# A change to a kernel

A Trainium2 kernel in raw Bass. Each change is traced through the code before it is run; then its result is given, and at the end why.

## The inputs

From the reference program:

~~~python
D_MODEL = 1024
BATCH = 1
SEQ = 1024
DEPTH = 2
ROPE_THETA = 10000.0
NORM_EPS = 1e-6
Q_BLOCK = 128
DIFF_HEADS = 4
DIFF_HEAD_DIM = 64
DIFF_QK_WIDTH = DIFF_HEADS * 2 * DIFF_HEAD_DIM
DIFF_WIDTH = DIFF_HEADS * 2 * DIFF_HEAD_DIM
DIFF_SUBLN_EPS = 1e-5
MLA_HEADS = 4
MLA_NOPE_DIM = 64
MLA_ROPE_DIM = 32
MLA_V_DIM = 64
MLA_Q_RANK = 256
MLA_KV_RANK = 128
MLA_WIDTH = MLA_HEADS * MLA_V_DIM
RET_HEADS = 4
RET_QK_DIM = 64
RET_V_DIM = 64
RET_CHUNK = 128
RET_QK_WIDTH = RET_HEADS * RET_QK_DIM
RET_WIDTH = RET_HEADS * RET_V_DIM
RET_GN_EPS = 1e-6
MIX_WIDTH = DIFF_WIDTH + MLA_WIDTH + RET_WIDTH
IN_SIZES = (DIFF_QK_WIDTH, DIFF_QK_WIDTH, DIFF_WIDTH,
            MLA_Q_RANK, MLA_KV_RANK, MLA_ROPE_DIM,
            RET_QK_WIDTH, RET_QK_WIDTH, RET_WIDTH, RET_WIDTH)
IN_COLS = sum(IN_SIZES)
FFN_HIDDEN = -(-8 * D_MODEL // (3 * 256)) * 256
kernel_name = "hybrid_diff_mla_retention_block"
_drawn_inputs = setup_inputs
def setup_inputs(seed: int = 0) -> dict:
    key = jax.random.key(seed)
    ks = jax.random.split(key, 24)
    f32 = jnp.float32
    L = DEPTH
    def dense(k, shape, fan_in):
        return jax.random.normal(k, shape, f32) * (fan_in ** -0.5)
    def gain(k, shape):
        return 1.0 + 0.01 * jax.random.normal(k, shape, f32)
    x = jax.random.normal(ks[0], (BATCH, SEQ, D_MODEL), f32)
    positions = (jnp.arange(SEQ, dtype=jnp.int32)[None, :]
                 + jax.random.randint(ks[1], (BATCH, 1), 0, 1024, dtype=jnp.int32))
    return {
        "x": x,
        "positions": positions,
        "attn_norm": gain(ks[2], (L, D_MODEL)),
        "w_in": dense(ks[3], (L, D_MODEL, IN_COLS), D_MODEL),
        "diff_lam_q1": 0.1 * jax.random.normal(ks[4], (L, DIFF_HEAD_DIM), f32),
        "diff_lam_k1": 0.1 * jax.random.normal(ks[5], (L, DIFF_HEAD_DIM), f32),
        "diff_lam_q2": 0.1 * jax.random.normal(ks[6], (L, DIFF_HEAD_DIM), f32),
        "diff_lam_k2": 0.1 * jax.random.normal(ks[7], (L, DIFF_HEAD_DIM), f32),
        "diff_subln": gain(ks[8], (L, 2 * DIFF_HEAD_DIM)),
        "mla_q_norm": gain(ks[9], (L, MLA_Q_RANK)),
        "mla_w_uq": dense(ks[10], (L, MLA_Q_RANK, MLA_HEADS * (MLA_NOPE_DIM + MLA_ROPE_DIM)), MLA_Q_RANK),
        "mla_kv_norm": gain(ks[11], (L, MLA_KV_RANK)),
        "mla_w_ukv": dense(ks[12], (L, MLA_KV_RANK, MLA_HEADS * (MLA_NOPE_DIM + MLA_V_DIM)), MLA_KV_RANK),
        "ret_gn_w": gain(ks[13], (L, RET_WIDTH)),
        "ret_gn_b": 0.01 * jax.random.normal(ks[14], (L, RET_WIDTH), f32),
        "w_out": dense(ks[15], (L, MIX_WIDTH, D_MODEL), MIX_WIDTH),
        "ffn_norm": gain(ks[16], (L, D_MODEL)),
        "w_gate": dense(ks[17], (L, D_MODEL, FFN_HIDDEN), D_MODEL),
        "w_up": dense(ks[18], (L, D_MODEL, FFN_HIDDEN), D_MODEL),
        "w_down": dense(ks[19], (L, FFN_HIDDEN, D_MODEL), FFN_HIDDEN),
        "final_norm": gain(ks[20], (D_MODEL,)),
    }
def setup_inputs(seed=0):
    import zlib
    import numpy as np
    out = dict(_drawn_inputs(seed))
    spreads = {}
    factors = {'attn_norm': 3.706,
     'diff_subln': 7.842,
     'mla_q_norm': 8.0,
     'mla_kv_norm': 8.0,
     'ret_gn_w': 8.0,
     'ret_gn_b': 8.0,
     'ffn_norm': 6.233,
     'final_norm': 5.914}
    for name, (base, spread) in spreads.items():
        noise = np.random.default_rng([zlib.crc32(name.encode()), seed]).standard_normal(out[name].shape)
        drawn = base * np.exp(spread * noise) if base else spread * noise
        out[name] = jnp.asarray(drawn.astype(out[name].dtype))
    for name, factor in factors.items():
        out[name] = (out[name] * factor).astype(out[name].dtype)
    return out
~~~

## The kernel

This version passes the check below. Parts that the changes do not touch are left out, as marked.

~~~python
import math
from contextlib import ExitStack
import numpy as np
import concourse.bass as bass
from concourse import mybir
F32 = mybir.dt.float32
F32R = mybir.dt.float32r
I32 = mybir.dt.int32
ALU = mybir.AluOpType
ACT = mybir.ActivationFunctionType
AX_X = mybir.AxisListType.X
P = 128
DEPTH = 2
SEQ = 1024
D = 1024
T = SEQ // P
# ... lines 17 to 22 left out
RET_HEADS, RET_DIM = 4, 64
RET_PAIRS = RET_HEADS // 2
FFN = 2816
HALF = FFN // 2
PAIRS = HALF // P
KH = KD // 2
# ... lines 29 to 35 left out
MIX_RET = DIFF_W + MLA_HEADS * MLA_V
# ... lines 37 to 48 left out
RING = 2 * KD + 4 * (T + PT_RINGS) + (T + 4 * (2 * T + PT_RINGS)) + 2 * T + 2 * KD + NORM2_RINGS
# ... lines 50 to 59 left out
    ring, after = 2 * KD, {}
# ... lines 61 to 78 left out
PER = dict(
# ... lines 80 to 82 left out
    z_done=Z_UNITS, z_free=Z_UNITS, rope_ab=6 * T, rope_sum=6 * T, v_hi=6 * T,
    s_done=2 * DIFF_HEADS * T + MLA_HEADS * T, s_max=2 * DIFF_HEADS * T + MLA_HEADS * T,
    s_exp=2 * DIFF_HEADS * T + MLA_HEADS * T,
    inv_sum=ATT_UNITS, lam_ratio=DIFF_HEADS * T, p_ready=DIFF_HEADS * T, pv_done=ATT_UNITS, o_free=ATT_UNITS,
    o_sq=DIFF_HEADS * T, o_ms=3 * DIFF_HEADS * T, o_rr=DIFF_HEADS * T, o_out=ATT_UNITS,
# ... lines 88 to 96 stand in the diff
    gu=7 * 2 * PAIRS,
    u_s1=2 * PAIRS, u_s2=2 * PAIRS, u_s3=2 * PAIRS, u_g0=2 * PAIRS, u_u1=2 * PAIRS, u_u0=2 * PAIRS, u_c=2 * PAIRS, u_g1=2 * PAIRS,
    a_0=2 * PAIRS, a_1=2 * PAIRS, a_sum=4 * PAIRS, a_out=16 * 7 * PAIRS,
# ... lines 100 to 112 left out
def gu_order(first):
    return GU_FIRST if first else GU_ORDER
def gu_count(p, g, m, first=False):
# ... lines 116 to 139 left out
def hybrid_block_kernel(nc, x, positions, attn_norm, w_in, diff_lam_q1, diff_lam_k1, diff_lam_q2, diff_lam_k2,
# ... lines 141 to 149 left out
    KB = 1024
    HT, WSLOT, XREG, EREG, MREG, CREG = 0, 64 * KB, 128 * KB, 160 * KB, 176 * KB, 200 * KB
    def sb(name, shape, dt, at):
        return nc.alloc_sbuf_tensor_at(name, shape, dt, offset=base + at)
# ... lines 154 to 169 left out
    X = sb("X", [P, T, D], F32, XREG)
# ... lines 171 to 201 left out
    mq_a = [sb(f"mq_a{i}", [P, MLA_HEADS, 2, 16], F32, EREG + 5120 + 1024 * i) for i in range(2)]
    mq_b = [sb(f"mq_b{i}", [P, MLA_HEADS, 2, 16], F32, EREG + 5632 + 1024 * i) for i in range(2)]
# ... lines 204 to 207 left out
    rt_hi = [sb(f"rt_hi{i}", [P, 2, P], F32R, HT + (56 + i) * KB) for i in range(3)]
    rt_lo = [sb(f"rt_lo{i}", [P, 2, P], F32R, HT + (59 + i) * KB) for i in range(3)]
    rk_hi = [sb(f"rk_hi{i}", [P, P], F32R, EREG + 10 * KB + 512 * i) for i in range(2)]
    rk_lo = [sb(f"rk_lo{i}", [P, P], F32R, EREG + 11 * KB + 512 * i) for i in range(2)]
    rv = [sb(f"rv{i}", [P, 2, 2, RET_DIM], F32R, HT + (24 + i) * KB) for i in range(5)]
    r_z = [sb(f"r_z{n}", [P, 4 * P], F32, slots[1] + (16 + 2 * n) * KB if n < T else
              slots[1] + (12 + 2 * (n - T)) * KB if n < T + 2 else MREG + (2 * (n - T - 3) if n > T + 2 else 10) * KB)
           for n in range(2 * T)]
    r_ab = (sb("r_a", [P, 4, 2, 32], F32, slots[1] + 8 * KB + 512), sb("r_b", [P, 4, 2, 32], F32, slots[1] + 9 * KB + 512))
    r_rot = [z[:, 0:2 * P].rearrange("p (v d) -> p v d", v=4) for z in r_z]
    r_at = sb("r_at", [P, 2 * P], F32, EREG + 4 * KB)
# ... lines 219 to 225 stand in the diff
    row_square = sb("row_square", [P, D], F32, MREG + 16 * KB)
    def h_part(name, at):
# ... lines 228 to 232 left out
    first, second = slice(0, 512), slice(512, SEQ)
    low, high = slice(0, KH), slice(KH, KD)
    def h_quarter(k, n):
        return ht_hi[:, k, n], ht_lo[:, k, n], ht_lo_raw[:, k, n]
    HX = {1: h_quarter(low, first), 2: h_quarter(high, first), 3: h_quarter(high, second), 5: h_quarter(low, second),
# ... lines 238 to 284 left out
    def small(*shape):
        size = int(np.prod(shape))
        taken[0] += size
        cols = stats[:, taken[0] - size:taken[0]]
        if len(shape) == 1:
            return cols
        names = "abc"[:len(shape)]
        return cols.rearrange(f"p ({' '.join(names)}) -> p {' '.join(names)}", **dict(zip(names, shape)))
    xz = small(2, 4)
# ... lines 294 to 298 left out
    q_gain = small(2)
    kv_gain = small(1)
    lam_sum = small(2)
    lam_exp = small(2)
    neg_lam = small(1)
    row_ss = small(T)
    row_ms = small(T)
    row_rstd = small(T)
    neg_max = small(2, 2)
    exp_sum = small(2, 2)
    inv_sum = small(4, 2)
    ratio = small(2)
    o_ss = small(2)
    o_ms = small(2)
    o_rs = small(2)
    o_rr = small(2)
# ... lines 315 to 325 stand in the diff
    lam_vec = sb("lam_vec", [P, 4, DIFF_DIM], F32, MREG + 20 * KB)
    lam_prod = sb("lam_prod", [P, DIFF_DIM], F32, MREG + 21 * KB)
    ctx = ExitStack()
    with ctx:
        ctx.enter_context(nc.allow_non_contiguous_dma(reason="columns of gains and positions, a few KB"))
        banks = ctx.enter_context(nc.psum_tensor("banks", [P, 8, 512], F32))
        S = {name: ctx.enter_context(nc.semaphore(name)) for name in PER}
        S |= {name: ctx.enter_context(nc.semaphore(name)) for name in
              ("passed", "const_in", "x_in0", "x_in1", "pos_in", "tab_dve", "tab_act", "ident_ok", "half_ok", "final_in", "f_sq", "f_ms", "f_rstd", "f_scaled", "y_pool", "y_dve",
                 "y_out0", "y_out1", "y_out2", "y_out3")}
        SCORE = [banks[:, 0:2, :].rearrange("p b n -> p (b n)"), banks[:, 2:4, :].rearrange("p b n -> p (b n)")]
        Z_BANK, O_BANK = 4, 7
        def z_bank(u):
            return O_BANK if u < T and u % 2 else Z_BANK
# ... lines 340 to 345 stand in the diff
            return T - 1 - unit % T
        DIFF_UNITS = DIFF_HEADS * T
# ... lines 348 to 351 left out
        RET_UNITS = RET_PAIRS * T
        ret_unit_at = {(7 if n < T else 13) + n: n for n in range(RET_UNITS)}
        ROUND_RET = (0, 16)
        RET_STEPS = range(RET_UNITS + 8)
        ROUND_OUT = {0: 2, 2: 3}
        MIXED_BLOCKS = [(half, k) for half in range(2) for k in range(KD - 2)]
        RET_BASE = RING - NORM2_RINGS - 2 * KD - RET_UNITS
        RET_TR_BANK, MIXED_BANK = TR_BANKS
        def out_bank(t):
            return banks[:, Z_BANK if t == 0 else t % 4, :]
# ... lines 362 to 371 left out
        def _(sp):
            sp.dma_start(consts[:], const_dram).then_inc(S["const_in"], 16)
            sp.dma_start(ident[:], const_dram[:, C_IDENT:C_IDENT + P]).then_inc(S["const_in"], 16)
            sp.dma_start(xz[:], const_dram[:, C_XZ:C_XZ + 8]).then_inc(S["const_in"], 16)
# ... lines 376 to 452 left out
                sp.sem_inc(S["passed"], 1)
                load_out(1)
                sp.wait_ge(S["x_saved"], L * PER["x_saved"] + 16)
                sp.sem_inc(S["passed"], 1)
# ... lines 457 to 478 left out
                sp.sem_inc(S["passed"], 1)
# ... lines 480 to 509 left out
                sp.sem_inc(S["passed"], 1)
# ... lines 511 to 525 left out
                        sp.sem_inc(S["passed"], 1)
# ... lines 527 to 547 left out
        def _(pe):
# ... lines 549 to 551 left out
            def products(bank, pairs, first=True, last=True, resumes=False):
                mm = None
                for i, (lhsT, rhs) in enumerate(pairs):
                    mm = pe.matmul(bank, lhsT, rhs, start=first and i == 0, stop=last and i == len(pairs) - 1,
                                   skip_group_check=resumes)
                return mm
            def split(a, b):
                return [(a[0], b[0]), (a[0], b[1]), (a[1], b[0])]
            with pe.Fori(0, DEPTH) as L:
# ... lines 561 to 714 left out
                def mla_scores(a):
# ... lines 716 to 720 left out
                    for c in range(0, (t + 1) * P, 512):
                        n = min(512, (t + 1) * P - c)
                        products(SCORE[j % 2][:, c:c + n],
                                 split((mq_hi[:, tokens(t)], mq_lo[:, tokens(t)]), (mk_hi[:, c:c + n], mk_lo[:, c:c + n])),
                                 last=c + n != (t + 1) * P)
# ... lines 726 to 732 left out
                def mla_output(a):
# ... lines 734 to 740 left out
                    for kb in range(t + 1):
                        mm = pe.matmul(banks[:, O_BANK, 0:2 * P], m_v[:, kb, h].rearrange("p c d -> p (c d)"),
# ... lines 743 to 827 left out
                def fill(u, i, bank):
                    if first_products_at(u):
                        first_product(u, i)
                    else:
                        keep_clock(1, bank)
                def ret_inner(u, p, t):
                    n = p * T + t
                    pe.wait_ge(S["tr_free"], L * PER["tr_free"] + ret_ready[n])
                    if n >= 1:
                        pe.wait_ge(S["r_at"], L * PER["r_at"] + n)
                    hi, lo = rt_hi[n % 3], rt_lo[n % 3]
                    fill(u, 0, RET_INNER[0])
                    for j in range(2):
                        at_ = slice(64 * j, 64 * j + 64)
                        mm = products(banks[:, RET_INNER[j], 0:P], split((hi[at_, 1, :], lo[at_, 1, :]), (hi[at_, 0, :], lo[at_, 0, :])))
                    mm.then_inc(S["ri_done"], 1)
                    if t < T - 1:
                        n_s = p * (T - 1) + t
                        pe.wait_ge(S["r_kzhi"], L * PER["r_kzhi"] + n + 1)
                        pe.wait_ge(S["r_kzlo"], L * PER["r_kzlo"] + n + 1)
                        pe.wait_ge(S["r_vlo"], L * PER["r_vlo"] + n + 1)
                        if n_s >= 1:
                            pe.wait_ge(S["r_st"], L * PER["r_st"] + n_s)
                        fill(u, 1, RET_STATE)
                        products(banks[:, RET_STATE, 0:P], split((rk_hi[n % 2][:], rk_lo[n % 2][:]), (rv[n % 5][:, :, 0, :], rv[n % 5][:, :, 1, :])))\
                            .then_inc(S["rs_done"], 1)
                def ret_output(u, p, t):
                    n = p * T + t
# ... lines 856 to 877 stand in the diff
                            split((ht_hi[:, k, tokens(t)], ht_lo[:, k, tokens(t)]), (w_o[c][0][:, k, :], w_o[c][1][:, k, :]))]
                def first_blocks(t):
                    if t == 1:
                        pe.wait_ge(S["r_at"], L * PER["r_at"] + 2 * T)
                    if t == 4:
                        pe.wait_ge(S["tr_free"], L * PER["tr_free"] + mixed_ring[0])
                    products(out_bank(t), out_pairs(0, t, range(KD - 2)))
# ... lines 885 to 887 left out
                for u in RET_STEPS:
                    if u < RET_UNITS:
# ... lines 890 to 892 left out
                    if 0 <= u - 1 < RET_UNITS:
# ... lines 894 to 898 left out
                    if u == RET_UNITS + 1:
                        first_blocks(1)
# ... lines 901 to 907 stand in the diff
                    pe.wait_ge(S["r_mx"], L * PER["r_mx"] + T // 2 + 2 * half + 2)
                    transpose_rows(mixed_rows[:, 4 * half:4 * half + 4, :], "mix_in", 16, range(KD - 2, KD), n_banks=2)
# ... lines 910 to 913 left out
                for q in range(2 * T):
# ... lines 915 to 917 left out
                    if q <= 4:
                        products(out_bank(q), out_pairs(c, t, range(KD - 2, KD)), first=False, resumes=True).then_inc(S["out_done"], 1)
                    else:
# ... lines 921 to 924 left out
                        products(out_bank(q), out_pairs(c, t, range(KD))).then_inc(S["out_done"], 1)
# ... lines 926 to 936 left out
                def gate_up(g, has_before):
                    for m in range(2):
                        order = gu_order(not has_before and m == 0)
                        for i, p in enumerate(order):
# ... lines 941 to 943 left out
                            if has_before:
                                last = {1: "u_g0", 6: "u_s3", 5: "u_c", 4: "u_u0"}.get(p)
# ... lines 946 to 976 left out
                for i in range(DN_STEPS):
# ... lines 978 to 990 left out
                    for j in range(4):
                        mm = products(banks[:, (4 if p in (6, 7, 4) else 0) + j, :],
                                      split((a[0][:, tokens(j)], a[1][:, tokens(j)]), (b[0], b[1])),
                                      first=k == 0 and p not in (2, 7, 3), last=k == PAIRS - 1, resumes=p in (2, 7, 3))
                    mm.then_inc(S["d_step"], 1)
        @block.scalar
        def _(act):
# ... lines 998 to 1004 left out
            with act.Fori(0, DEPTH) as L:
# ... lines 1006 to 1020 left out
                def high_rows(half, gain, blocks=range(KD), ring_banks=NORM_BANKS):
                    for k in blocks:
                        r = round_ring()
                        act.activation(ht_hi[:, k, tokens(4 * half, 4)], banks[:, ring_banks[r % len(ring_banks)], :], ACT.Copy,
                                       scale=gain[:, k:k + 1] if gain is not None else 1.0).then_inc(S["tr_hi"], 1)
# ... lines 1026 to 1065 left out
                def exponentials(j, dst, a, m, t):
                    act.wait_ge(S["s_max"], L * PER["s_max"] + j + 1)
                    act.activation(dst, SCORE[j % 2][:, 0:(t + 1) * P], ACT.Exp, bias=neg_max[:, a % 2, m:m + 1],
                                   accum_out=exp_sum[:, a % 2, m:m + 1]).then_inc(S["s_exp"], 1)
# ... lines 1070 to 1077 left out
                def diff_square(a):
# ... lines 1079 to 1083 left out
                    act.activation(square_out[:], d_sum[a % 2][:], ACT.Square, scale=inv_sum[:, a % 4, 0:1],
                                   accum_out=o_ss[:, a % 2:a % 2 + 1]).then_inc(S["o_sq"], 1)
# ... lines 1086 to 1091 left out
                def mla_squares(u):
# ... lines 1093 to 1097 left out
                    act.activation(m_square[:, 0:KV_RANK], m_z[:, u, Q_RANK:Q_RANK + KV_RANK], ACT.Square,
                                   accum_out=m_ss[:, 1, u:u + 1]).then_inc(S["m_sq"], 1)
# ... lines 1100 to 1155 left out
                def ret_gate_and_v(n):
                    if n >= 5:
                        act.wait_ge(S["ro_done"], L * PER["ro_done"] + n - 4)
                    act.wait_ge(S["rope_ab"], L * PER["rope_ab"] + ROPE_RET + n + 1)
                    act.activation(rv[n % 5][:, :, 0, :], r_z[n][:, 2 * P:3 * P].rearrange("p (j d) -> p j d", j=2), ACT.Copy).then_inc(S["v_hi"], 1)
                    act.activation(r_z[n][:, 3 * P:4 * P], r_z[n][:, 3 * P:4 * P], ACT.Silu).then_inc(S["r_gate"], 1)
                def ret_high_k(n):
                    act.wait_ge(S["rope_sum"], L * PER["rope_sum"] + ROPE_RET + n + 1)
                    if n >= 2:
                        act.wait_ge(S["ri_done"], L * PER["ri_done"] + n - 1)
                        if rs_count(n - 1):
                            act.wait_ge(S["rs_done"], L * PER["rs_done"] + rs_count(n - 1))
                    act.activation(rk_hi[n % 2][:], r_rot[n][:, 2:4, :].rearrange("p a d -> p (a d)"), ACT.Copy)\
                        .then_inc(S["r_kzhi"], 1)
                def rs_count(n):
                    return n - n // T
                def ret_high(n):
                    round_ring()
                    if n >= 3:
                        act.wait_ge(S["ro_done"], L * PER["ro_done"] + n - 2)
                    act.activation(rt_hi[n % 3][:].rearrange("p b n -> p (b n)"), banks[:, RET_TR_BANK, 0:2 * P], ACT.Copy)\
                        .then_inc(S["tr_hi"], 1)
                def ret_inner(n):
                    act.wait_ge(S["r_at"], L * PER["r_at"] + n + 1)
                    if n >= 2:
                        act.wait_ge(S["ro_done"], L * PER["ro_done"] + n - 1)
                    act.activation(r_at_hi[n % 2][:], r_at[:], ACT.Copy).then_inc(S["r_athi"], 1)
                    if n % T < T - 1:
# ... lines 1184 to 1204 stand in the diff
                    if a % T == 0:
                        ret_take_z(a)
                    if 0 <= a < MLA_UNITS:
# ... lines 1208 to 1216 left out
                            weights(CH_RET + p, [a - ROUND_RET[p]])
                    if a > MLA_UNITS:
                        n = a - MLA_UNITS - 1
                        ret_gate_and_v(n)
                        weights(CH_OUT, [n])
                for u in RET_STEPS:
                    if u < RET_UNITS:
                        ret_high(u)
# ... lines 1225 to 1232 stand in the diff
                        weights(CH_OUT, [ROUND_OUT[u]])
                    for half, k in mixed_blocks(u):
                        round_ring()
                        act.activation(ht_hi[:, k, tokens(4 * half, 4)], banks[:, MIXED_BANK, :], ACT.Copy).then_inc(S["tr_hi"], 1)
                for half in range(2):
                    high_rows(half, None, range(KD - 2, KD), TR_BANKS)
                weights(CH_OUT + 1)
                def gu_high(m, g, names):
                    for name in names:
# ... lines 1242 to 1246 left out
                        act.activation(fw[m][name][0][:], fw[m][name][2][:], ACT.Copy).then_inc(S["f_hi"], 1)
                def evict_rows(dst, blocks, n=512):
                    for k in blocks:
                        r = round_ring()
                        st = act.activation(dst[:, k % KH, 0:n], banks[:, NORM_BANKS[r % 4], 0:n], ACT.Copy, scale=ffn_gain[:, k:k + 1])
                        st.then_inc(S["tr_free"], 1)
                def h_high(p, src, cols=slice(0, 512)):
                    act.activation(HX[p][0][:, :, cols], src[:, :, cols], ACT.Copy).then_inc(S["h_hi"], 1)
# ... lines 1255 to 1266 left out
                def evict_last_tile():
                    evict_rows(HX[3][2], range(KH, KD), 3 * P)
                    r = round_ring()
                    for k in range(KH):
                        st = act.activation(f12[:, k, late], banks[:, NORM_BANKS[r % 4], tokens(k)], ACT.Copy, scale=ffn_gain[:, k:k + 1])
# ... lines 1272 to 1357 left out
        def _(dve):
# ... lines 1359 to 1385 left out
            with dve.Fori(0, DEPTH) as L:
# ... lines 1387 to 1397 left out
                def low_rows(half, gain, blocks=range(KD), ring_banks=NORM_BANKS):
                    for k in blocks:
                        r = low_ring()
                        at_ = tokens(4 * half, 4)
                        bank = banks[:, ring_banks[r % len(ring_banks)], :]
                        hi = ht_hi[:, k, at_].bitcast(F32)
                        if gain is None:
                            lo = dve.tensor_tensor(ht_lo[:, k, at_], bank, hi, ALU.subtract)
                        else:
                            lo = dve.scalar_tensor_tensor(ht_lo[:, k, at_], bank, gain[:, k:k + 1], hi, ALU.mult, ALU.subtract)
# ... lines 1408 to 1486 left out
                def mla_latents(half):
                    units = slice(4 * half, 4 * half + 4)
# ... lines 1489 to 1551 left out
                def mla_back(a):
                    if 0 <= a < MLA_UNITS:
# ... lines 1554 to 1556 left out
                        dve.tensor_reduce(m_sum[a % 2][:], banks[:, TR_BANKS[(ring[0] - 1) % 2], 0:P].rearrange("p (c d) -> p d c", c=2), AX_X, ALU.add)\
# ... lines 1558 to 1567 left out
                        mla_low(u - 4)
                def ret_rotate(n):
                    dve.wait_ge(S["z_free"], L * PER["z_free"] + Z_RET + n + 1)
# ... lines 1571 to 1577 stand in the diff
                    dve.tensor_tensor(rv[n % 5][:, :, 1, :], r_z[n][:, 2 * P:3 * P].rearrange("p (j d) -> p j d", j=2),
                                      rv[n % 5][:, :, 0, :].bitcast(F32), ALU.subtract).then_inc(S["r_vlo"], 1)
                def rs_count(n):
                    return n - n // T
                def ret_low(n):
                    low_ring()
                    dve.tensor_tensor(rt_lo[n % 3][:].rearrange("p b n -> p (b n)"), banks[:, RET_TR_BANK, 0:2 * P],
                                      rt_hi[n % 3][:].rearrange("p b n -> p (b n)").bitcast(F32), ALU.subtract).then_inc(S["tr_free"], 1)
                def ret_inner(n):
# ... lines 1587 to 1589 left out
                    dve.wait_ge(S["ri_done"], L * PER["ri_done"] + n + 1)
                    if n >= 1:
                        dve.wait_ge(S["r_atlo"], L * PER["r_atlo"] + n)
                    dve.tensor_tensor(r_at[:].rearrange("p (j n) -> p j n", j=2), banks[:, 0:2, 0:P], causal[:].unsqueeze(1).to_broadcast([P, 2, P]), ALU.mult).then_inc(S["r_at"], 1)
                    if n % T < T - 1:
# ... lines 1595 to 1598 left out
                            dve.wait_ge(S["r_stlo"], L * PER["r_stlo"] + i)
                        if n % T == 0:
                            st = dve.tensor_copy(r_st[:], banks[:, RET_STATE, 0:P])
# ... lines 1602 to 1625 stand in the diff
                        i = rs_count(n)
# ... lines 1627 to 1638 stand in the diff
                        negated_max(2 * DIFF_UNITS + a, a, 0, tile_of(a))
                    if a - 2 in ret_unit_at:
                        ret_rotate(ret_unit_at[a - 2])
# ... lines 1642 to 1646 left out
                    if a + T < MLA_UNITS:
                        mla_low(a + T)
                    mla_sum(a - 1)
# ... lines 1650 to 1665 stand in the diff
                        ret_state_low(u - 1)
                    for half, k in mixed_blocks(u):
                        low_ring()
                        at_ = tokens(4 * half, 4)
                        dve.tensor_tensor(ht_lo[:, k, at_], banks[:, MIXED_BANK, :], ht_hi[:, k, at_].bitcast(F32), ALU.subtract)\
                            .then_inc(S["tr_free"], 1)
                def gu_sums(m, g, has_before):
# ... lines 1673 to 1677 left out
                    dve.tensor_tensor(s1, fw_a21[m][:], a22, ALU.add).then_inc(S["f_sum"], 1)
# ... lines 1679 to 1689 left out
                for q in range(2 * T):
# ... lines 1691 to 1695 left out
                    dve.tensor_tensor(X[:, t, cols], X[:, t, cols], out_bank(q), ALU.add).then_inc(S["out_add"], 1)
# ... lines 1697 to 1712 left out
                def sums_of_halves():
# ... lines 1714 to 1718 left out
                    for k in range(KH):
                        st = dve.tensor_scalar(f22[:, k, late], banks[:, NORM_BANKS[(RING - 1) % 4], tokens(k)], ffn_gain[:, KH + k:KH + k + 1],
# ... lines 1721 to 1857 left out
        def _(pool):
            pool.memset(minus_half, -0.5).then_inc(S["half_ok"], 1)
            pool.wait_ge(S["half_ok"], 1)
            def inverse_root(out_, in_):
                return pool.tensor_tensor(out_, in_, minus_half[:, 0:in_.shape[1]], ALU.pow)
            with pool.Fori(0, DEPTH) as L:
# ... lines 1864 to 1871 left out
                        pool.sem_inc(S["passed"], 1)
# ... lines 1873 to 1875 left out
                def weights(chunk, parts=range(PARTS)):
# ... lines 1877 to 1884 left out
                    for i in parts:
                        pool.wait_ge(S["w_hi"], L * PER["w_hi"] + PARTS * chunk + i + 1)
                        k = slice(i * step, (i + 1) * step)
                        st = pool.tensor_tensor(w[1][:, k, :], w[2][:, k, :], w[0][:, k, :].bitcast(F32), ALU.subtract)
# ... lines 1889 to 1907 left out
                    pool.sem_inc(S["passed"], 1)
# ... lines 1909 to 1919 left out
                def mla_roots(half):
                    units = slice(4 * half, 4 * half + 4)
                    pool.wait_ge(S["m_sq"], L * PER["m_sq"] + 4 * half + 4)
                    pool.sem_inc(S["passed"], 1)
# ... lines 1924 to 1953 left out
                        pool.sem_inc(S["passed"], 1)
# ... lines 1955 to 1967 left out
                for step in range(MLA_UNITS + 3):
                    a = step - 3
                    if step - 2 in ret_unit_at:
                        n = ret_unit_at[step - 2]
                        pool.wait_ge(S["rope_ab"], L * PER["rope_ab"] + ROPE_RET + n + 1)
                        pool.tensor_tensor(r_rot[n], r_ab[0][:].rearrange("p v s d -> p v (s d)"),
                                           r_ab[1][:].rearrange("p v s d -> p v (s d)"), ALU.add).then_inc(S["rope_sum"], 1)
                    if a >= 0:
# ... lines 1976 to 1978 left out
                        pool.tensor_tensor(m_mx[a % 2][:], m_sum[a % 2][:], inv_sum[:, a % 4, 0:1].to_broadcast([P, MLA_V]), ALU.mult)\
# ... lines 1980 to 1985 left out
                def ret_low_k(n):
                    b = n % 2
                    pool.wait_ge(S["r_kzhi"], L * PER["r_kzhi"] + n + 1)
                    pool.tensor_tensor(rk_lo[b][:], r_rot[n][:, 2:4, :].rearrange("p a d -> p (a d)"), rk_hi[b][:].bitcast(F32), ALU.subtract)\
                        .then_inc(S["r_kzlo"], 1)
                def ret_inner(n):
# ... lines 1992 to 2009 stand in the diff
                        pool.wait_ge(S["ret_in"], L * PER["ret_in"] + PER["ret_in"])
                    pool.tensor_tensor(r_norm[b][:], r_norm[b][:], w, ALU.mult).then_inc(S["r_gw"], 1)
                    pool.wait_ge(S["r_gw"], L * PER["r_gw"] + m + 1)
                    pool.tensor_tensor(r_norm[b][:], r_norm[b][:], bias, ALU.add).then_inc(S["r_gb"], 1)
                    pool.wait_ge(S["r_gate"], L * PER["r_gate"] + 2 * m + 2)
                    pool.wait_ge(S["r_gb"], L * PER["r_gb"] + m + 1)
                    for i in range(2):
                        n = 2 * m + i
                        st = pool.tensor_tensor(mixed_rows[:, n % T, MIX_RET + p * P:MIX_RET + (p + 1) * P], r_norm[b][:, i, :],
                                                r_z[n][:, 3 * P:4 * P], ALU.mult)
                    st.then_inc(S["r_mx"], 1)
                def out_low(k):
                    pool.wait_ge(S["w_hi"], L * PER["w_hi"] + PARTS * CH_OUT + k // 2 + 1)
                    for n in (slice(0, 256), slice(256, 512)):
                        st = pool.tensor_tensor(w_o[0][1][:, k, n], w_o[0][2][:, k, n], w_o[0][0][:, k, n].bitcast(F32), ALU.subtract)
                    if k == KD - 1:
                        st.then_inc(S["w_lo"], 1)
                for u in RET_STEPS:
                    if u < RET_UNITS:
                        ret_low_k(u)
                    if 0 <= u - 1 < RET_UNITS:
# ... lines 2031 to 2040 stand in the diff
                def gu_low(m, g, first):
                    pool.wait_ge(S["f_sum"], L * PER["f_sum"] + g * 8 + (4 * m + 4))
                    for p in gu_order(first):
# ... lines 2044 to 2053 left out
                def add_down(p):
# ... lines 2055 to 2057 left out
                    for j in range(4):
                        pool.wait_ge(S[taken], L * PER[taken] + j + 1)
                        if p == 6:
                            pool.tensor_tensor(X[:, j, 512:D], X[:, j, 512:D], d_s2[:, j, :], ALU.add).then_inc(S["d_x12"], 1)
                        else:
                            for cols in (slice(0, 512), slice(512, D)):
                                pool.tensor_tensor(X[:, 4 + j, cols], X[:, 4 + j, cols], d_s1[:, j, :], ALU.add).then_inc(S["d_x2"], 1)
# ... lines 2065 to 2067 left out
            for i, t in enumerate(NORM_TILES):
                col = slice(t, t + 1)
                pool.wait_ge(S["f_sq"], i + 1)
                pool.tensor_scalar(row_ms[:, col], row_ss[:, col], 1.0 / D, NORM_EPS, ALU.mult, ALU.add).then_inc(S["f_ms"], 1)
# ... lines 2072 to 2099 left out
~~~

## The check

Each version is built for the chip and then run in the instruction-level simulator with its race detector on. The run must end, and the outputs must be finite and agree with the reference within bounds. A version can fail by a data race, a semaphore race, a deadlock, NaN or inf, wrong values, a read of memory that it has not written, or a refusal by the build. The simulator fills memory that was never written with NaN and refuses most reads of bytes that still belong to an earlier tile.

## Change 1, to the kernel above

~~~diff
--- before.py
+++ after.py
@@ -88,9 +88,9 @@
     mix_out0=8 * ATT_UNITS, mix_out1=8 * ATT_UNITS,
     m_sq=T, m_sq2=T, m_ms=2, m_rstd=2, m_kab=2, m_krope=3, u_done=T, m_nope=T, m_vhi=T, m_qab=T, u_free=T,
     m_qrope=T, m_cn=T,
-    r_vlo=2 * T, r_take=2 * T, r_nb=T, r_gate=2 * T, r_kzhi=2 * T, r_kzlo=2 * T, ri_done=2 * T, r_at=2 * T, r_athi=2 * T, r_atlo=2 * T,
+    r_vlo=2 * T, r_sq=T, r_ss=T, r_gate=2 * T, r_kzhi=2 * T, r_kzlo=2 * T, ri_done=2 * T, r_at=2 * T, r_athi=2 * T, r_atlo=2 * T,
     ro_done=2 * T, rs_done=2 * (T - 1), r_st=2 * (T - 1), r_sthi=2 * (T - 1), r_stlo=2 * (T - 1),
-    r_bn=2 * T, r_mv=2 * T, r_ms=T, r_rstd=T, r_on=2 * T, r_gw=T, r_gb=T, r_mx=T,
+    r_ms=T, r_rstd=T, r_on=T, r_gw=T, r_gb=T, r_mx=T,
     out_done=2 * T, out_add=2 * T,
     x_kept0=16 * 4, x_kept1=16 * 4, h_f32=1, h_hi=9, h_sum=7, h_lo=9,
     fw_in0=16 * 4 * PAIRS, fw_in1=16 * 4 * PAIRS, f_sum=4 * 2 * PAIRS, f_hi=7 * 2 * PAIRS, f_lo=7 * 2 * PAIRS,
@@ -219,7 +219,7 @@
     r_at_hi = [sb(f"r_at_hi{i}", [P, 2 * P], F32R, EREG + (5 + i) * KB) for i in range(2)]
     r_at_lo = [sb(f"r_at_lo{i}", [P, 2 * P], F32R, EREG + (7 + i) * KB) for i in range(2)]
     r_st = sb("r_st", [P, P], F32, MREG + 13 * KB)
-    r_sum = [sb(f"r_sum{i}", [P, 2, 2, RET_DIM], F32, EREG + (12 + i) * KB) for i in range(3)]
+    r_square = sb("r_square", [P, 2, 2, RET_DIM], F32, EREG + 12 * KB)
     r_st2 = [sb(f"r_st2{i}", [P, 2, P], F32R, HT + (29 + i) * KB) for i in range(3)]
     r_norm = [sb(f"r_norm{i}", [P, 2, P], F32, MREG + (17 + i) * KB) for i in range(2)]
     rows, rows1 = sb("rows", [P, 4, D], F32, MREG), sb("rows1", [P, 4, D], F32, EREG)
@@ -315,11 +315,10 @@
     m_ss = small(2, T)
     m_msq = small(2, T)
     m_rs = small(2, T)
-    bn = small(2, 2, 6)
-    mv = small(2, 4, 2)
-    r_rs = small(2, 4)
-    r_ms = small(2, 4)
-    r_nb = small(2, 4)
+    v_sum = small(2 * T, 2)
+    r_ss = small(2, 2, 2)
+    r_rs = small(2, 2, 2)
+    r_ms = small(2, 2, 2)
     minus_half = small(4)
     assert taken[0] <= 208, taken[0]
     assert base + at[0] <= nc.sbuf_usable_end, at[0] - CREG
@@ -340,6 +339,8 @@
         TR_BANKS = (5, 6)
         NORM_BANKS = (4, 5, 6, 7)
         RET_INNER, RET_STATE, RET_OUT = (0, 1), 7, (2, 3)
+        def ret_rows(n, units=1, j=slice(RET_OUT[0], RET_OUT[1] + 1)):
+            return banks[:, j, RET_DIM * (n % T):RET_DIM * (n % T + units)]
         def tokens(t, n=1):
             return slice(t * P, (t + n) * P)
         def tile_of(unit):
@@ -856,22 +857,22 @@
                     pe.wait_ge(S["r_athi"], L * PER["r_athi"] + n + 1)
                     pe.wait_ge(S["r_atlo"], L * PER["r_atlo"] + n + 1)
                     pe.wait_ge(S["r_vlo"], L * PER["r_vlo"] + n + 1)
-                    if n >= 1:
-                        pe.wait_ge(S["r_take"], L * PER["r_take"] + n)
+                    if n >= T:
+                        pe.wait_ge(S["r_on"], L * PER["r_on"] + (n - T) // 2 + 1)
                     if t >= 1:
                         pe.wait_ge(S["r_sthi"], L * PER["r_sthi"] + p * (T - 1) + t)
                         pe.wait_ge(S["r_stlo"], L * PER["r_stlo"] + p * (T - 1) + t)
-                    fill(u, 2, RET_OUT[0])
-                    def both_parts(j, hi, lo, sides, first, last):
-                        pe.matmul(banks[:, RET_OUT[j], 0:P].rearrange("p (c d) -> p c d", c=2), hi, sides, start=first, stop=False)
-                        return pe.matmul(banks[:, RET_OUT[j], 0:64], lo, sides[:, 0, :], start=False, stop=last)
+                    if u < RET_UNITS + 1:
+                        fill(u, 2, Z_BANK)
                     for j in range(2):
-                        mm = both_parts(j, r_at_hi[n % 2][:, tokens(j)], r_at_lo[n % 2][:, tokens(j)], rv[n % 5][:, j], True, t == 0)
+                        mm = products(ret_rows(n, j=RET_OUT[j]), split((r_at_hi[n % 2][:, tokens(j)], r_at_lo[n % 2][:, tokens(j)]),
+                                                            (rv[n % 5][:, j, 0, :], rv[n % 5][:, j, 1, :])), last=t == 0)
                     if t >= 1:
                         state = r_st2[(p * (T - 1) + t - 1) % 3]
                         for j in range(2):
                             at_ = slice(64 * j, 64 * j + 64)
-                            mm = both_parts(j, rt_hi[n % 3][at_, 0, :], rt_lo[n % 3][at_, 0, :], state[at_, :, at_], False, True)
+                            mm = products(ret_rows(n, j=RET_OUT[j]), split((rt_hi[n % 3][at_, 0, :], rt_lo[n % 3][at_, 0, :]),
+                                                                (state[at_, 0, at_], state[at_, 1, at_])), first=False)
                     mm.then_inc(S["ro_done"], 1)
                 def out_pairs(c, t, blocks):
                     return [pair for k in blocks for pair in
@@ -901,7 +902,7 @@
                     if 0 <= u - 2 < RET_UNITS:
                         ret_output(u, (u - 2) // T, (u - 2) % T)
                 first_blocks(4)
-                pe.wait_ge(S["r_take"], L * PER["r_take"] + 2 * T)
+                pe.wait_ge(S["r_on"], L * PER["r_on"] + T)
                 first_blocks(2)
                 ring_empty()
                 def last_blocks(half):
@@ -1184,21 +1185,20 @@
                         i = rs_count(n)
                         act.wait_ge(S["r_st"], L * PER["r_st"] + i + 1)
                         act.activation(r_st2[i % 3][:, 0, :], r_st[:], ACT.Copy, scale=cd[:, n // T:n // T + 1]).then_inc(S["r_sthi"], 1)
-                def ret_normed(n):
-                    m, i = n // 2, n % 2
-                    b = m % 2
-                    act.wait_ge(S["r_nb"], L * PER["r_nb"] + m + 1)
-                    if m >= 2:
-                        act.wait_ge(S["r_mx"], L * PER["r_mx"] + m - 1)
-                    for j in range(2):
-                        st = act.activation(r_norm[b][:, i, 64 * j:64 * j + 64], r_sum[m % 3][:, i, j, :], ACT.Identity,
-                                            bias=r_nb[:, b, 2 * i + j:2 * i + j + 1], scale=r_rs[:, b, 2 * i + j:2 * i + j + 1])
-                    st.then_inc(S["r_on"], 1)
+                def ret_squares(m):
+                    act.wait_ge(S["ro_done"], L * PER["ro_done"] + 2 * m + 2)
+                    if m >= 1:
+                        act.wait_ge(S["r_ss"], L * PER["r_ss"] + m)
+                    act.activation(r_square[:].rearrange("p j i d -> p j (i d)"), ret_rows(2 * m, 2), ACT.Square).then_inc(S["r_sq"], 1)
                 def ret_take_z(a):
                     if a in ret_unit_at:
                         n = ret_unit_at[a]
                         act.wait_ge(S["z_done"], L * PER["z_done"] + Z_RET + n + 1)
-                        act.activation(r_z[n][:], banks[:, Z_BANK, :], ACT.Copy).then_inc(S["z_free"], 1)
+                        act.activation(r_z[n][:, 0:2 * P], banks[:, Z_BANK, 0:2 * P], ACT.Copy)
+                        for j in range(2):
+                            v = slice(2 * P + RET_DIM * j, 2 * P + RET_DIM * (j + 1))
+                            act.activation(r_z[n][:, v], banks[:, Z_BANK, v], ACT.Copy, scale=xz[:, n // T, j:j + 1], accum_out=v_sum[:, n, j:j + 1])
+                        act.activation(r_z[n][:, 3 * P:4 * P], banks[:, Z_BANK, 3 * P:4 * P], ACT.Copy).then_inc(S["z_free"], 1)
                 for a in MLA_STEPS:
                     if 0 <= a - 1 < MLA_UNITS:
                         high_probs(DIFF_UNITS + a - 1, tile_of(a - 1), mpt_hi[(a - 1) % 2], 1)
@@ -1225,8 +1225,8 @@
                         ret_high_k(u)
                     if u + 2 < RET_UNITS:
                         ret_gate_and_v(u + 2)
-                    if 0 <= u - 7 < RET_UNITS:
-                        ret_normed(u - 7)
+                    if u % 2 == 0 and 0 <= u // 2 - 2 < RET_UNITS // 2:
+                        ret_squares(u // 2 - 2)
                     if 0 <= u - 1 < RET_UNITS:
                         ret_inner(u - 1)
                     if u in ROUND_OUT:
@@ -1571,7 +1571,7 @@
                     if n:
                         dve.wait_ge(S["rope_sum"], L * PER["rope_sum"] + ROPE_RET + n)
                     v = r_z[n][:, 2 * P:3 * P].rearrange("p (j d) -> p j d", j=2)
-                    dve.tensor_tensor(v, v, xz[:, n // T, 0:2].unsqueeze(2).to_broadcast([P, 2, RET_DIM]), ALU.mult)
+                    dve.scalar_tensor_tensor(v, v_sum[:, n, :].unsqueeze(2).to_broadcast([P, 2, RET_DIM]), -1.0 / RET_DIM, v, ALU.mult, ALU.add)
                     rotate(r_z[n][:, 0:2 * P], r_ab[0], r_ab[1], n % T).then_inc(S["rope_ab"], 1)
                 def ret_low_v(n):
                     dve.wait_ge(S["v_hi"], L * PER["v_hi"] + ROPE_RET + n + 1)
@@ -1602,24 +1602,11 @@
                         else:
                             st = dve.scalar_tensor_tensor(r_st[:], r_st[:], cd[:, p:p + 1], banks[:, RET_STATE, 0:P], ALU.mult, ALU.add)
                         st.then_inc(S["r_st"], 1)
-                def ret_take(n):
-                    m, i = n // 2, n % 2
-                    dve.wait_ge(S["ro_done"], L * PER["ro_done"] + n + 1)
-                    if m >= 3:
-                        dve.wait_ge(S["r_on"], L * PER["r_on"] + 2 * (m - 2))
-                    dve.tensor_reduce(r_sum[m % 3][:, i], banks[:, RET_OUT[0]:RET_OUT[1] + 1, 0:P].rearrange("p j (c d) -> p j d c", c=2),
-                                      AX_X, ALU.add).then_inc(S["r_take"], 1)
-                def ret_moments(n):
-                    m, i = n // 2, n % 2
-                    dve.wait_ge(S["r_take"], L * PER["r_take"] + n + 1)
-                    for j in range(2):
-                        st = dve.bn_stats(bn[:, i, j, :], r_sum[m % 3][:, i, j, :])
-                    st.then_inc(S["r_bn"], 1)
-                    dve.wait_ge(S["r_bn"], L * PER["r_bn"] + n + 1)
-                    dve.sem_inc(S["passed"], 1)
-                    for j in range(2):
-                        st = dve.bn_aggr(mv[:, m % 2, 2 * i + j, :], bn[:, i, j, :])
-                    st.then_inc(S["r_mv"], 1)
+                def ret_sums(m):
+                    dve.wait_ge(S["r_sq"], L * PER["r_sq"] + m + 1)
+                    if m >= 2:
+                        dve.wait_ge(S["r_ms"], L * PER["r_ms"] + m - 1)
+                    dve.tensor_reduce(r_ss[:, m % 2], r_square[:], AX_X, ALU.add).then_inc(S["r_ss"], 1)
                 def ret_state_low(n):
                     p = n // T
                     if n % T < T - 1:
@@ -1627,12 +1614,20 @@
                         dve.wait_ge(S["r_sthi"], L * PER["r_sthi"] + i + 1)
                         dve.scalar_tensor_tensor(r_st2[i % 3][:, 1, :], r_st[:], cd[:, p:p + 1], r_st2[i % 3][:, 0, :].bitcast(F32),
                                                  ALU.mult, ALU.subtract).then_inc(S["r_stlo"], 1)
-                def ret_offset(m):
+                def ret_mean_squares(m):
+                    b, p = m % 2, 2 * m // T
+                    dve.wait_ge(S["r_ss"], L * PER["r_ss"] + m + 1)
+                    if m >= 2:
+                        dve.wait_ge(S["r_rstd"], L * PER["r_rstd"] + m - 1)
+                    dve.scalar_tensor_tensor(r_ms[:, b], r_ss[:, b], 1.0 / RET_DIM, xz[:, p, 2:4].unsqueeze(2).to_broadcast([P, 2, 2]),
+                                             ALU.mult, ALU.add).then_inc(S["r_ms"], 1)
+                def ret_normed(m):
                     b = m % 2
                     dve.wait_ge(S["r_rstd"], L * PER["r_rstd"] + m + 1)
                     if m >= 2:
-                        dve.wait_ge(S["r_on"], L * PER["r_on"] + 2 * (m - 1))
-                    dve.scalar_tensor_tensor(r_nb[:, b, :], mv[:, b, :, 0], -1.0, r_rs[:, b, :], ALU.mult, ALU.mult).then_inc(S["r_nb"], 1)
+                        dve.wait_ge(S["r_mx"], L * PER["r_mx"] + m - 1)
+                    dve.tensor_tensor(r_norm[b][:].rearrange("p i (j d) -> p j i d", j=2), ret_rows(2 * m, 2).rearrange("p j (i d) -> p j i d", i=2),
+                                      r_rs[:, b].unsqueeze(3).to_broadcast([P, 2, 2, RET_DIM]), ALU.mult).then_inc(S["r_on"], 1)
                 for a in MLA_STEPS:
                     mla_take(a - 3)
                     if a < MLA_UNITS and a % T:
@@ -1650,16 +1645,17 @@
                     if a > MLA_UNITS:
                         ret_low_v(a - MLA_UNITS - 1)
                 for u in RET_STEPS:
-                    if 0 <= u - 3 < RET_UNITS:
-                        ret_take(u - 3)
+                    m = u // 2 - 2
+                    if u % 2 == 1 and 0 <= m < RET_UNITS // 2:
+                        ret_sums(m)
                     if u < RET_UNITS:
                         ret_low(u)
+                    if u % 2 == 1 and 0 <= m < RET_UNITS // 2:
+                        ret_mean_squares(m)
                     if 0 <= u - 1 < RET_UNITS:
                         ret_inner(u - 1)
-                    if 0 <= u - 3 < RET_UNITS:
-                        ret_moments(u - 3)
-                    if u >= 6 and u % 2 == 0 and u // 2 - 3 < RET_UNITS // 2:
-                        ret_offset(u // 2 - 3)
+                    if u % 2 == 0 and 0 <= m - 1 < RET_UNITS // 2:
+                        ret_normed(m - 1)
                     if u + 2 < RET_UNITS:
                         ret_low_v(u + 2)
                     if 0 <= u - 1 < RET_UNITS:
@@ -1992,18 +1988,14 @@
                     pool.wait_ge(S["r_athi"], L * PER["r_athi"] + n + 1)
                     pool.tensor_tensor(r_at_lo[n % 2][:], r_at[:], r_at_hi[n % 2][:].bitcast(F32), ALU.subtract).then_inc(S["r_atlo"], 1)
                 def ret_root(m):
-                    b, p = m % 2, 2 * m // T
-                    pool.wait_ge(S["r_mv"], L * PER["r_mv"] + 2 * m + 2)
+                    b = m % 2
+                    pool.wait_ge(S["r_ms"], L * PER["r_ms"] + m + 1)
                     if m >= 2:
-                        pool.wait_ge(S["r_on"], L * PER["r_on"] + 2 * (m - 1))
-                    pool.sem_inc(S["passed"], 1)
-                    pool.tensor_tensor(r_ms[:, b, :].rearrange("p (i j) -> p i j", i=2), mv[:, b, :, 1].rearrange("p (i j) -> p i j", i=2),
-                                       xz[:, p, 2:4].unsqueeze(1).to_broadcast([P, 2, 2]), ALU.add).then_inc(S["r_ms"], 1)
-                    pool.wait_ge(S["r_ms"], L * PER["r_ms"] + m + 1)
-                    inverse_root(r_rs[:, b, :], r_ms[:, b, :]).then_inc(S["r_rstd"], 1)
+                        pool.wait_ge(S["r_on"], L * PER["r_on"] + m - 1)
+                    inverse_root(r_rs[:, b].rearrange("p j i -> p (j i)"), r_ms[:, b].rearrange("p j i -> p (j i)")).then_inc(S["r_rstd"], 1)
                 def ret_finish(m):
                     b, p = m % 2, 2 * m // T
-                    pool.wait_ge(S["r_on"], L * PER["r_on"] + 2 * m + 2)
+                    pool.wait_ge(S["r_on"], L * PER["r_on"] + m + 1)
                     cols = slice(p * P, (p + 1) * P)
                     w, bias = (x[:, cols].unsqueeze(1).to_broadcast([P, 2, P]) for x in (gn_w, gn_b))
                     if m == 0:
@@ -2031,10 +2023,8 @@
                         ret_inner(u - 1)
                     if u >= 5 and u % 2 == 1 and (u - 5) // 2 < RET_UNITS // 2:
                         ret_root((u - 5) // 2)
-                    if u >= 9 and u % 2 == 1 and u != RET_UNITS - 1:
-                        ret_finish((u - 9) // 2)
-                    if u == RET_UNITS:
-                        ret_finish((u - 10) // 2)
+                    if u >= 7 and u % 2 == 1 and (u - 7) // 2 < RET_UNITS // 2:
+                        ret_finish((u - 7) // 2)
                     if u < KD:
                         out_low(u)
                 weights(CH_OUT + 1)
~~~

### Trace

1. Inventory, in diff order.
 - PER: r_take, r_nb, r_bn, r_mv go. r_sq=T, r_ss=T come. r_on drops from 2T to T.
 - r_sum (3 KB at EREG+12K) becomes r_square (1 KB there).
 - Stats: bn, mv, r_nb go; v_sum comes; r_ss, r_rs, r_ms are (2,2,2).
 - ret_rows(n) names 64 columns of banks 2 and 3.
 - PE ret_output: wait on r_on for n>=T, fill into Z_BANK, per-unit columns. Tail wait is r_on T.
 - ACT: ret_squares replaces ret_normed; ret_take_z becomes four activations.
 - DVE: v is centred; ret_sums, ret_mean_squares and ret_normed are new; ret_take, ret_moments, ret_offset go.
 - Pool: shorter ret_root; ret_finish runs at odd u>=7.

2. Space and shapes. Removed stats are 24+16+8+8+8=64 floats; added are 32+8+8+8=56, so `taken[0] <= 208` stays true. r_square is 2*2*64*4 = 1024 bytes inside old r_sum space. ret_rows(2m,2) is [P,2,128], like r_square viewed "p j (i d)". The reduce gives [P,2,2] in (j,i). `xz[:, p, 2:4].unsqueeze(2)` broadcasts j over i, and r_rs.unsqueeze(3) is [P,2,2,1]. minus_half has 4 columns for the flattened 4. Shapes agree.

3. Arithmetic. Does dropping the mean change the norm? `accum_out=v_sum[:, n, j:j+1]` holds the sum over d of xz*v, and `-1.0 / RET_DIM` times it plus v centres v. Each output row is linear in v over tokens, so its mean over d is zero up to the split's rounding. The mean square is then the variance, and the same xz eps is added. The values hold.

4. v_sum before read: ACT writes it in ret_take_z, `z_free` sits on the last of the four activations, and ACT is strict FIFO. DVE waits `Z_RET + n + 1`. Each n has its own pair of columns. ACT now reads xz itself; the const_in waits are in left-out lines, but z_done comes down a long chain from constants, so nothing printed shows a fault.

5. Matmul groups. Unit n writes columns 64*(n%8) of bank 2, then of bank 3. n=0: columns 0..63, start, stop at t==0. n=1: columns 64..127; start clears the bank's bits, not its data. Unit 0's group is already closed, so nothing is lost. t>=1: three products, then three with first=False, with no other start in that bank between them. Column 511 ends n=7. n=8 reuses columns 0..63 after r_on>=1, the read of pair 0; n=15 waits r_on>=4, pair 3. Reuse is covered.

6. fill now goes to Z_BANK, which is also out_bank(0). ret_take_z is finished before ACT's RET steps, and PE has passed r_athi, so no reader remains. At u=17 the guard `u < RET_UNITS + 1` skips it. Which rounds hold first_product lies in left-out lines; no clobber is visible.

7. Counters. squares(m) at ACT u=2m+4, sums and mean_squares at DVE 2m+5, root at Pool 2m+5, normed at DVE 2m+6, finish at Pool 2m+7. m=0: 4,5,5,6,7. m=3: 10,11,11,12,13. m=7: 18,19,19,20,21, inside range(24). Each semaphore reaches 8=T; the PE tail wait on r_on T is met.

8. A cycle? squares(m) wants ro_done 2m+2, from PE step 2m+3. That output wants r_athi 2m+2 from ACT step 2m+2 and r_atlo from Pool step 2m+2, both earlier. DVE normed(m) wants r_rstd from Pool step 2m+5, which wants r_athi 2m+5, that is, r_at from DVE step 2m+5. PE n=8 at step 10 wants normed(0), DVE step 6. Nothing closes a cycle.

9. Buffer reuse. r_square: squares waits r_ss m. r_ss[b]: sums waits r_ms m-1. r_ms[b]: DVE waits r_rstd m-1. r_rs[b]: Pool waits r_on m-1. r_norm[b]: DVE waits r_mx m-1. The removed DVE ro_done wait also guarded rv, rt_lo and r_st2; those come through v_hi, tr_hi and r_sthi, whose ACT writers wait ro_done. All closed by bytes.

10. Banks, not bytes. Before, PE's `pe.wait_ge(S["r_take"], ... + n)` kept it out of banks 2 and 3 until DVE had read unit n-1, and DVE alone read them. That wait is gone for n<T, and for n>=T the new one covers only a pair four pairs back. Can PE write while ACT reads? Take m=0. ACT step 4 reads banks 2 and 3, columns 0..127, after ro_done>=2. PE's output n=2 at step 4 writes bank 2, columns 128..191. It waits r_athi>=3 and r_atlo>=3; r_athi 3 comes from ACT ret_inner(2) at step 3, before squares(0). It also waits r_vlo, r_sthi and r_stlo, all from earlier work. No wait on r_sq exists on PE, so the two are unordered.

11. Later trips. m=5: squares(5) reads columns 128..383 in part (128..255) after ro_done>=12, while n=12 writes columns 256..319 of the same bank after r_on>=3. Correction: squares(5) reads only 128..255. Still unordered.

12. Two readers: at u=6 ACT squares(1) reads columns 128..255 of banks 2 and 3, having waited ro_done>=4 and r_ss>=1. DVE normed(0) reads columns 0..127 of the same banks after r_rstd>=1. Neither waits for the other. PE writes n=4 there too.

13. The Trainium skill's page "PSUM — Partial Sum Buffer" states that two engines on one bank and quadrant at once collide whatever the columns, reads against reads included, and that the guard must be by bank. All 128 partitions are used, so quadrants do not separate them.

14. Weighing. Data flow, counts, values and space hold. The unordered sharing of banks 2 and 3 starts at the first pair and recurs every pair. The remaining doubt is whether the detector judges PSUM by bank or by bytes; byte by byte, the r_on wait of n>=T closes the riskiest access. Since the check counts a bank conflict as a data race, the forecast is a conflict between PE's unit 2 and ACT's ret_squares(0).

Verdict before the run: it fails with a data race (chance of passing: 46 in 100).

### Result

The version failed with a data race.

~~~text
PsumBankConflict: PSUM bank conflict (core 0): PE WRITE(banks) and the earlier Activation READ(banks) both use PSUM bank 2, partitions 0-31, and nothing orders them: the earlier instruction is Activation instruction #600 and engine PE is only synchronized with Activation instructions through #594.
Prior Instruction I-11632 : ACT Activation wait:S[ro_done]>=R[Activation_tmp_9384] out=[dt.float32@r_square_218_set:[[256, 128], [1, 256]]] in=[dt.float32@banks_set+1024:[[4096, 128], [512, 2], [1, 128]], 0, 1, 0] func=ActivationFunctionType.Square  update:S[r_sq]++1
Current Instruction I-6435 :  PE Matmult out=[dt.float32@banks_set+1152:[[4096, 128], [1, 64]]] in=[dt.float32r@rv2_191_set:[[256, 128], [1, 64]], dt.float32r@r_at_hi0_213_set:[[256, 128], [1, 128]]] start_tensor_calc=True stop_tensor_calc=False tile_size=(128, 128) tile_position=(0, 0) 
~~~

## Trying a fix

Step 10 found it: the PE write is unit 2 (`banks_set+1152`, column 128 of bank 2), the Activation read, #600, is `ret_squares(0)`; PE knows Activation only through #594. Step 12 adds `ret_normed`. A repair must order all three engines per bank, so even outputs and `ret_normed` gain waits.

~~~diff
--- before.py
+++ after.py
@@ -858,6 +858,8 @@
                     pe.wait_ge(S["r_atlo"], L * PER["r_atlo"] + n + 1)
                     pe.wait_ge(S["r_vlo"], L * PER["r_vlo"] + n + 1)
-                    if n >= T:
-                        pe.wait_ge(S["r_on"], L * PER["r_on"] + (n - T) // 2 + 1)
+                    if n >= 2 and n % 2 == 0:
+                        pe.wait_ge(S["r_sq"], L * PER["r_sq"] + n // 2)
+                    if n >= 4 and n % 2 == 0:
+                        pe.wait_ge(S["r_on"], L * PER["r_on"] + n // 2 - 1)
                     if t >= 1:
                         pe.wait_ge(S["r_sthi"], L * PER["r_sthi"] + p * (T - 1) + t)
@@ -1624,4 +1626,5 @@
                 def ret_normed(m):
                     b = m % 2
+                    dve.wait_ge(S["r_sq"], L * PER["r_sq"] + min(m + 2, T))
                     dve.wait_ge(S["r_rstd"], L * PER["r_rstd"] + m + 1)
                     if m >= 2:
~~~

Between outputs 2m+3 and 2m+4, `ret_squares(m + 1)` runs first and `ret_normed(m)` second; output 2m+4 waits for both, and odd outputs follow in PE order. At step 2m+6 neither reader needs an output of that step, so no cycle appears, and `min` bounds the last count at 8. The new waits also cover the old column reuse. The remaining risk is a hidden fault in left-out lines, such as `fill` into `Z_BANK` or the earlier `ret_finish`. Chance of passing: 77 in 100.

The patched version passed the check.

The run confirms that the waits order banks 2 and 3 for all three engines, without deadlock; it was not run on a chip. The patch cures the fault and keeps direct reads from PSUM. It gives up the overlap of PE's output with the pair reads, and of `ret_squares(m + 1)` with `ret_normed(m)`. No run tested the DVE wait alone, so its need is not proven. The forecast's worry about `fill` rests on left-out lines.

## Why change 1 failed

The deciding rule is that PSUM must be ordered by bank and quadrant, not by byte; the Trainium skill's PSUM page states it. Before the change, `r_take` made PE wait until DVE, the only reader of the output banks, had emptied the previous unit.

A chip would be exposed too. That page reports that a TensorE write overlapping a ScalarE read in one bank and quadrant raises `PSUM_COLLISION` and mostly gives the reader wrong data. How often the two overlap here is not run.

The trace in hindsight. Step 10 decided it. Step 11 is false in "reads columns 128..383 in part": `ret_squares(5)` reads 128 to 255, as the step then says itself.

The doubt in step 14, bank or bytes, is settled: the two accesses share no byte and were still refused. Step 12's second fault, `ret_squares(1)` against DVE's `ret_normed(0)`, was never reported by a run; the patched version orders that pair as well. Step 6 left the placing of `first_product` to left-out lines, and step 4 the early wait for `xz`.

To carry over. When a change packs successive PSUM results into column slices of one bank and drops the per-result wait, check each pair of engines by bank and quadrant: disjoint columns do not order a matmul against the reader of an earlier slice.
